# A change to a kernel

A Trainium2 kernel in raw Bass. Each change is traced through the code before it is run; then its result is given, and at the end why.

## The inputs

From the reference program:

~~~python
D_MODEL = 1024
BATCH = 1
SEQ = 1024
DEPTH = 2
CHUNK = 64
N_META = 16
HEAD_DIM = 64
N_GROUPS = 4
GROUP_W = D_MODEL // N_GROUPS
MIX_W = N_GROUPS * GROUP_W
CONV_K = 3
SWA_HEADS = GROUP_W // HEAD_DIM
SWA_KV_HEADS = SWA_HEADS // 2
SWA_GQA = SWA_HEADS // SWA_KV_HEADS
SWA_WINDOW = 128
SWA_WIN_CHUNKS = SWA_WINDOW // CHUNK
ROPE_THETA = 500000.0
ROPE_DIMS = HEAD_DIM // 4
RET_HEADS = GROUP_W // HEAD_DIM
RET_THETA = 10000.0
RET_EPS = 1e-6
RWKV_HEADS = GROUP_W // HEAD_DIM
DECAY_LORA = 32
A_LORA = 32
V_LORA = 32
G_LORA = 64
RWKV_GN_EPS = 64e-5
D_FF = 256 * round(8 * D_MODEL / 3 / 256)
LN_EPS = 1e-5
ALPHA = (2 * DEPTH) ** 0.25
BETA = (8 * DEPTH) ** -0.25
CONV_P = 3 * GROUP_W
SWA_P = SWA_HEADS * HEAD_DIM + 2 * SWA_KV_HEADS * HEAD_DIM
RET_P = 4 * GROUP_W
RWKV_SIZES = (GROUP_W, GROUP_W, GROUP_W, DECAY_LORA, A_LORA, G_LORA)
RWKV_P = sum(RWKV_SIZES)
IN_SIZES = (CONV_P, SWA_P, RET_P, RWKV_P)
IN_P = sum(IN_SIZES)
~~~

The reference program's inputs, by name, type and shape:

~~~text
x: float32 [1, 1024, 1024]
meta_tokens: float32 [16, 1024]
ln_in_g: float32 [1024]
ln_in_b: float32 [1024]
w_in: float32 [2, 1024, 3200]
conv_w: float32 [2, 3, 256]
swa_sinks: float32 [2, 4]
rwkv_mu: float32 [2, 896]
rwkv_w0: float32 [2, 256]
rwkv_w_up: float32 [2, 32, 256]
rwkv_a0: float32 [2, 256]
rwkv_a_up: float32 [2, 32, 256]
rwkv_g_up: float32 [2, 64, 256]
rwkv_k_k: float32 [2, 256]
rwkv_k_a: float32 [2, 256]
rwkv_r_k: float32 [2, 4, 64]
rwkv_gn_w: float32 [2, 256]
rwkv_gn_b: float32 [2, 256]
rwkv_v0: float32 [1, 256]
rwkv_v_down: float32 [1, 256, 32]
rwkv_v_up: float32 [1, 32, 256]
w_out: float32 [2, 1024, 1024]
ln1_g: float32 [2, 1024]
ln1_b: float32 [2, 1024]
ffn_w_up: float32 [2, 1024, 5632]
ffn_conv_w: float32 [2, 3, 5632]
ffn_w_down: float32 [2, 2816, 1024]
ln2_g: float32 [2, 1024]
ln2_b: float32 [2, 1024]
~~~

## The kernel

This version passes the check below. Parts that the changes do not touch are left out, as marked.

~~~python
from contextlib import ExitStack
import concourse.bass as bass
import numpy as np
from concourse import mybir
F32 = mybir.dt.float32
ALU = mybir.AluOpType
ACT = mybir.ActivationFunctionType
AX = mybir.AxisListType
DEPTH, D, META, SEQ = 2, 1024, 16, 1024
TOK = META + SEQ
P = 128
KD = D // P
D_FF = 2816
KF = D_FF // P
NUP = 2 * KF
HD = 64
ALPHA = (2 * DEPTH) ** 0.25
LN_EPS, RET_EPS, GN_EPS = 1e-5, 1e-6, 64e-5
DECAY_SCALE = float(np.exp(-0.5))
NEG = -1e30
SLOTS = 5
CHUNKS = [(0, META + 2 * P)] + [(META + 2 * P * c, 2 * P) for c in range(1, 4)]
NCH = len(CHUNKS)
CW = CHUNKS[0][1]
NU = DEPTH * NCH
NT = 1 + SEQ // P
TILES = [(0, META)] + [(META + P * j, P) for j in range(SEQ // P)]
def layer_of(u):
    return u // NCH
def chunk_of(u):
    return CHUNKS[u % NCH]
def tiles_of(u):
    c = u % NCH
    if c == 0:
        return [(0, 0, META), (1, META, P), (2, META + P, P)]
    return [(2 * c + 1, 0, P), (2 * c + 2, P, P)]
def nth_tile(u, j):
    return layer_of(u) * NT + j
def tiles_before(u):
    return nth_tile(u, tiles_of(u)[0][0])
IN_TILES = ["lo", "r0", "r1", "k0", "k1", "v0", "v1", "cc0", "cx0", "cb0", "cc1", "cx1", "cb1",
# ... lines 42 to 63 stand in the diff
        SMALL_PREV[_u, _name] = _last.get(SMALL_BANK[_name])
# ... lines 65 to 71 stand in the diff
            if u and m == 0:
                out.append((u - 1, "mean2"))
# ... lines 74 to 81 left out
BLOCKS = all_blocks()
AT = {key: i for i, key in enumerate(BLOCKS)}
# ... lines 84 to 86 left out
FREED = []
_n = [0, 0]
for _u, _name in BLOCKS:
# ... lines 90 to 104 left out
USES = all_uses()
# ... lines 106 to 112 left out
C_AT = {}
for _c, _s in C_SIZES.items():
    C_AT[_c] = sum(C_SIZES[m] for m in C_AT)
NC_COLS = sum(C_SIZES.values())
P_SIZES = dict(mu=7, w0=2, a0=2, v0=2, k_k=2, k_a=2, r_k=2, gn_w=2, gn_b=2, conv=6, ffn=3 * NUP, sink=4,
               up=256, vdown=64, vup=256, ln1=2 * KD, ln2=2 * KD)
P_AT = {}
for _c, _s in P_SIZES.items():
    P_AT[_c] = sum(P_SIZES[m] for m in P_AT)
NP_COLS = sum(P_SIZES.values())
# ... lines 123 to 131 left out
def alongside(main, *sides):
    for _ in main:
        for side in sides:
            next(side, None)
# ... lines 136 to 138 left out
def rest(*sides):
    live = list(sides)
    while live:
        live = [side for side in live if next(side, "ended") != "ended"]
def advance(program, steps):
    for _ in range(steps):
        next(program, None)
def chain(*programs):
    for program in programs:
        yield from program
def late(steps, program):
    for _ in range(steps):
        yield
    yield from program
def build(nc, x, meta, weights, params, ln_in, consts, tables, out):
    with ExitStack() as ctx:
        def sb(name, cols):
            return ctx.enter_context(nc.sbuf_tensor(name, [P, cols], F32))
        hT = sb("hT", KD * TOK)[:, :].rearrange("p (k t) -> p k t", k=KD)
        vfirst = sb("vfirst", 2 * TOK)[:, :].rearrange("p (k t) -> p k t", k=2)
# ... lines 159 to 171 left out
        sqsum, rstdT, meanT = sb("sqsum", CW), sb("rstdT", CW), sb("meanT", CW)
# ... lines 173 to 178 left out
        tab = sb("tab", 4 * CW)[:, :].rearrange("p (k t) -> p k t", k=4)
        con = sb("con", NC_COLS)
        par = sb("par", DEPTH * NP_COLS)
        small = sb("small", 300)
        ln_in_sb = sb("ln_in_cols", 2 * KD)
# ... lines 184 to 201 left out
        def c(name, n=None):
            a = C_AT[name]
            return con[:, a:a + (n or C_SIZES[name])]
        def pc(u, name, i=0):
            a = layer_of(u) * NP_COLS + P_AT[name] + i
            return par[:, a:a + 1]
# ... lines 208 to 210 left out
        def row(name, n, a=0):
            return rows[:, ROW[name], 2 + a:2 + a + n]
        def row2(name, n, a=0):
            return rows[:, ROW[name + "0"]:ROW[name + "0"] + 2, 2 + a:2 + a + n]
        def temp(name, n):
            return gT[:, TEMP[name], 0:n]
        def temp2(name, n):
            return gT[:, TEMP[name + "0"]:TEMP[name + "0"] + 2, 0:n]
        ident = c("ident")
        eps_ln, eps_ret, eps_gn = (con[:, C_AT["eps"] + i:C_AT["eps"] + i + 1] for i in range(3))
        psum = ctx.enter_context(nc.psum_tensor("psum", [P, 8, 512], F32))
        def bank(b):
            return psum[:, b, :]
        R0, R1, R2, R3, BX, BY = 2, 3, 4, 5, 6, 7
# ... lines 225 to 229 left out
        PCp = small_cols(36).rearrange("p (t c) -> p t c", t=2)
        ws1, ws2, ws3 = (small_cols(12) for _ in range(3))
        mx, nm, rsum, es, den, rden, sk4 = (small_cols(4) for _ in range(7))
        def sem(name):
            return ctx.enter_context(nc.semaphore(name))
        S = {name: sem(name) for name in (
# ... lines 236 to 239 left out
            "w_ttc", "w_lkv", "w_lkvc", "w_au", "w_auc", "w_get", "w_gt1", "w_gts", "w_ets", "w_fc", "w_z", "w_znew",
            "w_y", "w_yc", "w_cent", "w_sq", "w_ssq", "w_sd", "w_norm", "w_yT", "w_yTc", "w_mix",
# ... lines 242 to 248 stand in the diff
        s_out = [sem(f"out_done{i}") for i in range(2)]
        block = ctx.enter_context(nc.Block())
# ... lines 251 to 254 left out
        def load_input(j, eng):
            src = x[0, P * (j - 1):P * j, :] if j else meta
# ... lines 257 to 268 left out
        def _(sp):
            first = C_AT["first_end"]
# ... lines 271 to 274 left out
            for i, (l, which, u, name, q) in enumerate(USES):
                if i >= SLOTS:
                    _, _, u0, name0, q0 = USES[i - SLOTS]
                    if q0 is None or q0 in (10, 21):
                        sp.wait_ge(S["blk"], AT[u0, name0] + 1)
                    else:
                        sp.wait_ge(S["down_k"], 20 * u0 + q0 + (0 if q0 > 10 else 1))
                sp.dma_start(slots[:, i % SLOTS, :], weights[l, which]).then_inc(s_slot[i % SLOTS], 16)
                if i == 1:
                    sp.dma_start(par[:, 0:NP_COLS], params[0]).then_inc(S["in_par"], 16)
                if i == 2:
                    sp.dma_start(con[:, first:], consts[:, first:]).then_inc(S["in_con"], 16)
                if name == "lo":
                    t0, n = chunk_of(u)
                    if u:
                        sp.wait_ge(S["a_rope"], 3 * u)
                        sp.wait_ge(S["r_rope"], 4 * u)
                    sp.dma_start(tab[:, :, 0:n], tables[:, :, t0:t0 + n]).then_inc(S["tab_loaded"], 16)
                if 5 < i < 5 + NT - 2:
                    load_input(i - 3, sp)
                if i == 30:
                    sp.dma_start(par[:, NP_COLS:], params[1]).then_inc(S["in_par"], 16)
        @block.gpsimd
        def _(g):
# ... lines 299 to 331 left out
        def _(a):
            act = a.activation
            def evac(u, name, dst, func=ACT.Copy, bias=None, parts=P):
                i, n = AT[u, name], chunk_of(u)[1]
                a.wait_ge(S["blk"], i + 1)
                kw = {} if bias is None else dict(bias=bias[:parts])
                act(dst[:parts], psum[:parts, i % 2, :n], func, **kw).then_inc(S["evA"], 1)
            def input_tile(j):
                t0, n = TILES[j]
                a.wait_ge(S["in_mv"], j + 1)
                act(sd3[j % 3][:n], mv3[j % 3][:n, 1:2], ACT.Sqrt, bias=eps_ln[:n]).then_inc(S["in_sd"], 1)
# ... lines 343 to 349 stand in the diff
                yield
            def ln_squares(i):
                t0, n = chunk_of(i // 2)
# ... lines 353 to 358 left out
            def ln_affine(i):
                u, ph = divmod(i, 2)
                t0, n = chunk_of(u)
                gb = pcs(u, "ln2" if ph else "ln1")
                for m in range(KD):
                    a.wait_ge(S["ln_norm"], KD * i + m + 1)
                    act(hT[:, m, t0:t0 + n], hT[:, m, t0:t0 + n], ACT.Identity, bias=gb[:, KD + m:KD + m + 1],
                        scale=gb[:, m:m + 1]).then_inc(S["ln_hT"], 1)
            def small(u, name, dst, func=ACT.Copy, bias=None, parts=P):
                n = chunk_of(u)[1]
                a.wait_ge(S["small"], SMALL_AT[u, name] + 1)
                kw = {} if bias is None else dict(bias=bias[:parts])
                act(dst[:parts], psum[:parts, SMALL_BANK[name], :n], func, **kw).then_inc(S["smallA"], 1)
            def project(u):
                n, l = chunk_of(u)[1], layer_of(u)
                squares = ln_squares(2 * (u - 1)) if u else iter(())
                def feature(name):
                    i = AT[u, name]
                    a.wait_ge(S["blk"], i + 1)
                    act(last7[:, u % 2, MIXED.index(name):MIXED.index(name) + 1], psum[:, i % 2, n - 1:n], ACT.Copy)
                    act(row(name, n), psum[:, i % 2, :n], ACT.Copy).then_inc(S["evA"], 1)
                def fine():
                    return range(2 if u == 0 else 0)
                if u:
# ... lines 383 to 467 stand in the diff
                return act(y[:, :, 1], odd[:n, 0:128].rearrange("p (t k) -> p t k", t=2), ACT.Copy)
            def rwkv(u):
                for i, (j, off, n) in enumerate(tiles_of(u)):
                    nth, w = nth_tile(u, j), min(n, HD)
                    a.wait_ge(S["w_tr"], nth + 1)
                    act(BK[:n], bank(R0)[:n].rearrange("p (t m k) -> p t m k", t=2, m=2), ACT.Copy).then_inc(S["w_trc"], 1)
# ... lines 474 to 571 left out
            def ffn(u):
# ... lines 573 to 576 left out
                for f in range(NUP):
# ... lines 578 to 583 left out
                    act(buf[:, 2:2 + n], psum[:, i % 2, :n], ACT.Copy).then_inc(S["evA"], 1)
# ... lines 585 to 587 left out
                silu(KF - 1)
# ... lines 589 to 601 stand in the diff
                    rest(ln_squares(2 * u - 1))
                    evac(u - 1, "var2", rstdT[:, :chunk_of(u - 1)[1]], ACT.Sqrt, eps_ln)
# ... lines 604 to 620 left out
        def _(pe):
# ... lines 622 to 633 left out
            def feature(u, name, pairs, steps_after=()):
                i, n = AT[u, name], chunk_of(u)[1]
                bank_free(i)
                for k, (lhsT, rhs) in enumerate(pairs):
                    ins = mm(psum[:, i % 2, :n], lhsT, rhs, start=k == 0, stop=k == len(pairs) - 1)
                    if k in steps_after:
                        yield
                ins.then_inc(S["blk"], 1)
            def dense(u, name, src, steps_after=()):
                w = next_slot()
                yield from feature(u, name, [(w[:, k * P:(k + 1) * P], src[k]) for k in range(KD)], steps_after)
            def small(u, name, pairs, parts=P):
                prev, b, n = SMALL_PREV[u, name], SMALL_BANK[name], chunk_of(u)[1]
                if prev:
                    pe.wait_ge(S["smallV" if small_by_vector(prev) else "smallA"], SMALL_FREED[u, prev])
                for k, (lhsT, rhs) in enumerate(pairs):
                    ins = mm(psum[:parts, b, :n], lhsT, rhs, start=k == 0, stop=k == len(pairs) - 1)
                ins.then_inc(S["small"], 1)
            def h_of(u):
                t0, n = chunk_of(u)
                return [hT[:, k, t0:t0 + n] for k in range(KD)]
            def ln_mean(i):
                u, ph = divmod(i, 2)
                pe.wait_ge(S["dm_sum"], 7 * i + 7)
                rest(feature(u, f"mean{ph + 1}", [(c("mean"), xsum[:, i % 2, :chunk_of(u)[1]])]))
            def ln_var(i):
                u, ph = divmod(i, 2)
                pe.wait_ge(S["ln_sqs"], 7 * i + 7)
                rest(feature(u, f"var{ph + 1}", [(c("mean"), sqsum[:, :chunk_of(u)[1]])]))
            def input_tile(j):
                t0, n = TILES[j]
# ... lines 665 to 675 left out
                ins.then_inc(S["in_T"], 1)
                yield
            def project(u):
                n, h, l = chunk_of(u)[1], h_of(u), layer_of(u)
                a = l * NP_COLS
# ... lines 681 to 753 stand in the diff
                for i, (j, off, n) in enumerate(tiles_of(u)):
# ... lines 755 to 898 left out
                    pe.wait_ge(S["in_hT"], max(tiles[-1][0] + 1, 5))
# ... lines 900 to 983 left out
            def finish_tiles(u):
                for i, (uu, j, off) in enumerate(last_tiles()):
                    if uu == u:
# ... lines 987 to 991 left out
                        t0 = TILES[j][0]
# ... lines 993 to 998 left out
            def mixer_out(u):
                n = chunk_of(u)[1]
                nt = len(tiles_of(u))
                pe.wait_ge(S["conv"], 2 * u + 2)
# ... lines 1003 to 1008 stand in the diff
                        ln_mean(2 * u - 1)
# ... lines 1010 to 1032 left out
            pe.wait_ge(S["in_first"], 32)
            rest(*(input_tile(j) for j in range(3)))
            pe.wait_ge(S["in_con"], 16)
# ... lines 1036 to 1042 stand in the diff
                if u + 1 < NU:
                    if u + 1 == NCH:
                        pe.wait_ge(S["in_par"], 32)
# ... lines 1046 to 1056 left out
        def _(v):
            tt, ts, stt = v.tensor_tensor, v.tensor_scalar, v.scalar_tensor_tensor
            done = [0]
            def step(ins):
                ins.then_inc(S["vec"], 1)
                done[0] += 1
                return done[0]
            def after(k):
                v.wait_ge(S["vec"], k)
            def read_out(u, name):
                v.wait_ge(S["evA"], FREED[AT[u, name]])
            def input_tile(j):
                t0, n = TILES[j]
# ... lines 1070 to 1075 left out
                v.bn_aggr(mv3[j % 3][:n], bn3[j % 3][:n, 0:12]).then_inc(S["in_mv"], 1)
                yield
                v.wait_ge(S["in_sd"], j + 1)
                k = step(v.reciprocal(rstd3[j % 3][:n], sd3[j % 3][:n]))
                after(k)
# ... lines 1081 to 1086 stand in the diff
                x, xs = hT[:, m, t0:t0 + n], xsum[:, inst % 2, :n]
                v.wait_ge(S["blk"], i + 1)
                stt(x, x, ALPHA, psum[:, i % 2, :n], ALU.mult, ALU.add).then_inc(S["evV"], 1)
# ... lines 1090 to 1095 left out
            def ln_center(inst):
                u, ph = divmod(inst, 2)
                t0, n = chunk_of(u)
                i = AT[u, f"mean{ph + 1}"]
                v.wait_ge(S["blk"], i + 1)
                v.tensor_copy(meanT[:, :n], psum[:, i % 2, :n]).then_inc(S["evV"], 1)
# ... lines 1102 to 1124 left out
            def project(u):
# ... lines 1126 to 1145 left out
                def key_scale(ct, k):
                    v.wait_ge(S["mixed"], k)
                    ts(row(f"q{ct}", n), row(f"k{ct}", n), pc(u, "k_k", ct), None, ALU.mult).then_inc(S["kx"], 1)
                def short_conv(ct):
# ... lines 1150 to 1161 left out
                    for tap in (1, 0):
                        after(k)
# ... lines 1164 to 1295 stand in the diff
                v.wait_ge(S["a_rope"], 3 * u + 3)
                k = step(v.tensor_copy(kbuf[:, :, KPAD:], temp("sk", n)[:, first:].rearrange("p (b s) -> p b s", b=2)))
                if c0:
                    k = step(v.tensor_copy(kbuf[:, :, 0:META], temp("sk", n)[:, None, 0:META].broadcast_to([P, 2, META])))
                after(k)
# ... lines 1301 to 1306 stand in the diff
                for i, (j, off, n) in enumerate(tiles):
# ... lines 1308 to 1463 left out
            def finish_tiles(u):
                for i, (uu, j, off) in enumerate(last_tiles()):
                    if uu == u:
                        v.wait_ge(S["end_T"], 2 * i + 2)
                        if i >= 2:
                            v.wait_ge(s_out[i % 2], 16 * (i // 2))
                        v.tensor_copy(obuf[:, i % 2, 512:1024], bank(BY)).then_inc(S["end_v"], 1)
# ... lines 1471 to 1476 stand in the diff
                    advance(program, 3)
                rest(program)
# ... lines 1479 to 1510 left out
            v.wait_ge(S["init"], 5)
            rest(*(input_tile(j) for j in range(3)))
            v.wait_ge(S["in_con"], 16)
# ... lines 1514 to 1520 stand in the diff
                if u + 1 < NU:
                    if u + 1 == NCH:
                        v.wait_ge(S["in_par"], 32)
# ... lines 1524 to 1533 left out
def constants():
    con = np.zeros((P, NC_COLS), np.float64)
# ... lines 1536 to 1555 left out
    lv = []
# ... lines 1557 to 1564 left out
    reset = np.ones((P, CW))
# ... lines 1566 to 1603 left out
        tag, ct = (name, 0) if name in ("lo", "sk", "sv") else (name[:-1], int(name[-1]))
# ... lines 1605 to 1613 left out
    up = a["ffn_w_up"].reshape(DEPTH, KD, P, 2, KF, P).transpose(0, 4, 3, 2, 1, 5)
# ... lines 1615 to 1638 left out
    con, tables = constants()
# ... lines 1640 to 1650 left out
~~~

## The check

Each version is built for the chip and then run in the instruction-level simulator with its race detector on. The run must end, and the outputs must be finite and agree with the reference within bounds. A version can fail by a data race, a semaphore race, a deadlock, NaN or inf, wrong values, a read of memory that it has not written, or a refusal by the build. The simulator fills memory that was never written with NaN and refuses most reads of bytes that still belong to an earlier tile.

## Change 1, to the kernel above

~~~diff
--- before.py
+++ after.py
@@ -42,22 +42,31 @@
             "rq0", "rq1", "rk0", "rk1", "rv0", "rv1", "rg0", "rg1", "sq0", "sq1", "sk", "sv"]
 N_IN = len(IN_TILES)
 UNIQUE = N_IN + KD + NUP + KF
+MIX_PART = ["lo", "r0", "r1", "k0", "k1", "v0", "v1"]
+RET_PART = ["rq0", "rq1", "rk0", "rk1", "rv0", "rv1", "rg0", "rg1"]
+CONV_PART = ["cc0", "cx0", "cb0", "cc1", "cx1", "cb1"]
+SWA_PART = ["sq0", "sq1", "sk", "sv"]
+def input_part(u):
+    return MIX_PART + ([] if u == 1 else RET_PART) + CONV_PART + SWA_PART
 def in_order(u):
-    mean, var = (["mean1"], ["var1"]) if u else ([], [])
-    return (["lo", "r0"] + mean + ["r1", "k0", "k1", "v0", "v1", "rq0", "rq1", "rk0"] + var
-            + ["rk1", "rv0", "rv1", "rg0", "rg1", "cc0", "cx0", "cb0", "cc1", "cx1", "cb1", "sq0", "sq1", "sk", "tq0", "sv",
-               "tq1", "tk"])
+    out = []
+    for i, name in enumerate(input_part(u)):
+        out += (["mean1"] if u and i == 2 else []) + (["var1"] if u and i == 10 else [])
+        out += ["tq0", "sv", "tq1", "tk"] if name == "sv" else [name]
+    return out
 SMALL_BANK = dict(lw0=2, la0=3, lg0=4, lw1=5, la1=6, lg1=7, ss0=2, ss1=3, lt=4, lv0=5, lv1=6, bo0=2, bo1=3,
                   pq0=6, pq1=7, pk0=4, pk1=5)
+EARLY = ("pq0", "pq1", "pk0", "pk1")
 def small_order(u):
-    return [name for name in SMALL_BANK if layer_of(u) or name not in ("lt", "lv0", "lv1")]
+    return [name for name in SMALL_BANK if (layer_of(u) or name not in ("lt", "lv0", "lv1"))
+            and not (u == 1 and name in EARLY)]
 def small_by_vector(name):
     return name[0] in "bp"
 SMALL_AT, SMALL_FREED, SMALL_PREV = {}, {}, {}
 _n = [0, 0]
-for _u in range(NU):
+for _u, _names in [(0, small_order(0)), (1, EARLY)] + [(_u, small_order(_u)) for _u in range(1, NU)]:
     _last = {}
-    for _name in small_order(_u):
+    for _name in _names:
         _n[small_by_vector(_name)] += 1
         SMALL_AT[_u, _name] = len(SMALL_AT)
         SMALL_FREED[_u, _name] = _n[small_by_vector(_name)]
@@ -65,7 +74,7 @@
         _last[SMALL_BANK[_name]] = _name
 RWKV_START, INPUT_START, SIDE_START = 12, 21, 40
 def all_blocks():
-    out = [(0, name) for name in in_order(0)]
+    out = [(0, name) for name in in_order(0)] + [(1, name) for name in RET_PART]
     for u in range(NU):
         for m in range(KD):
             out.append((u, f"out{m}"))
@@ -242,7 +251,7 @@
             "r_tr", "r_kc", "r_vc", "r_sc", "r_sm", "r_state", "r_o", "r_oc", "r_ssq", "r_sd", "r_mix",
             "a_kept", "a_window", "a_vt", "a_vtc", "a_sc", "a_scm", "a_max", "a_exp", "a_es", "a_pn", "a_pt", "a_ptc",
             "a_oT", "a_mix",
-            "in_first", "in_con", "in_par", "in_bn", "in_mv", "in_sd", "in_rstd", "in_norm", "in_T", "in_hT", "init",
+            "in_first", "in_con", "in_par", "in_bn", "in_mv", "in_sd", "in_rstd", "in_norm", "in_T", "in_hT", "in_hT_v", "init",
             "tab_loaded", "end_T", "end_a", "end_v")}
         s_slot = [sem(f"slot{i}_loaded") for i in range(SLOTS)]
         s_x = [sem(f"in_x{j}") for j in range(NT)]
@@ -343,7 +352,7 @@
                 yield
                 a.wait_ge(S["in_T"], j + 1)
                 b = R0 + 2 * j if j < 3 else BX
-                for k in range(KD):
+                for k in range(0, KD, 2 if j < 3 else 1):
                     ins = act(hT[:, k, t0:t0 + n], bank(b + k // 4)[:, (k % 4) * P:(k % 4) * P + n], ACT.Identity,
                               bias=ln_in_sb[:, KD + k:KD + k + 1], scale=ln_in_sb[:, k:k + 1])
                 ins.then_inc(S["in_hT"], 1)
@@ -383,85 +392,65 @@
                     a.wait_ge(S["w_mix"], 2 * u)
                     a.wait_ge(S["r_mix"], u)
                 a.wait_ge(S["halo7"], u + 1)
-                feature("lo")
-                yield
-                feature("r0")
-                yield
-                a.wait_ge(S["mixed"], 7 * u + 1)
-                act(row("lo", n)[0:32], row("lo", n)[0:32], ACT.Tanh).then_inc(S["lo_act"], 1)
-                act(row("lo", n)[64:128], row("lo", n)[64:128], ACT.Sigmoid).then_inc(S["lo_act"], 1)
-                feature("r1")
-                advance(squares, 2)
-                yield
-                feature("k0")
-                for ct in range(2):
-                    small(u, f"lw{ct}", temp(f"s{ct}", n), ACT.Sigmoid, pc(u, "w0", ct))
-                    small(u, f"la{ct}", temp(f"la{ct}", n), ACT.Sigmoid, pc(u, "a0", ct))
-                    small(u, f"lg{ct}", row(f"lg{ct}", n))
-                advance(squares, 2)
-                yield
-                feature("k1")
-                a.wait_ge(S["kx"], 2 * u + 1)
-                act(temp("m60", n), row("q0", n), ACT.Square).then_inc(S["ksq"], 1)
-                advance(squares, 2)
-                yield
-                feature("v0")
-                a.wait_ge(S["kx"], 2 * u + 2)
-                act(temp("m61", n), row("q1", n), ACT.Square).then_inc(S["ksq"], 1)
-                advance(squares, 2)
-                yield
-                feature("v1")
-                small(u, "ss0", temp("m70", n), ACT.Sqrt)
-                small(u, "ss1", temp("m71", n), ACT.Sqrt)
-                rest(squares)
-                yield
-                evac(u, "rq0", row("rq0", n))
-                if l:
-                    small(u, "lt", temp("lt", n), parts=32)
-                yield
-                evac(u, "rq1", row("rq1", n))
-                for ct in range(2 if l else 0):
-                    small(u, f"lv{ct}", temp(f"lv{ct}", n), ACT.Sigmoid, pc(u, "v0", ct))
-                yield
-                evac(u, "rk0", row("rk0", n))
-                a.wait_ge(S["cum"], 2 * u + 2)
-                act(temp2("m7", n), temp2("m6", n), ACT.Exp, scale=-DECAY_SCALE).then_inc(S["dexp"], 1)
-                act(temp2("s", n), temp2("m6", n), ACT.Exp, scale=DECAY_SCALE).then_inc(S["dexp"], 1)
-                yield
-                if u:
-                    evac(u - 1, "var1", rstdT[:, :chunk_of(u - 1)[1]], ACT.Sqrt, eps_ln)
-                evac(u, "rk1", row("rk1", n))
-                yield
-                evac(u, "rv0", row("rv0", n))
-                yield
-                for name, dst, func in (("rv1", row("rv1", n), ACT.Copy), ("rg0", row("rg0", n), ACT.Silu),
-                                        ("rg1", row("rg1", n), ACT.Silu)):
-                    for _ in fine():
-                        yield
-                    evac(u, name, dst, func)
-                    yield
-                if u:
-                    ln_affine(2 * (u - 1))
-                for name in ("cc0", "cx0", "cb0", "cc1", "cx1", "cb1"):
-                    for _ in fine():
-                        yield
-                    evac(u, name, temp(name, n))
-                    yield
-                for name, dst in (("sq0", row("sq0", n)), ("sq1", row("sq1", n)), ("sk", temp("sk", n))):
-                    for _ in fine():
-                        yield
-                    evac(u, name, dst)
-                    yield
-                for _ in fine():
-                    yield
+                for i, name in enumerate(input_part(u)):
+                    if u == 0 and i >= RWKV_START:
+                        yield
+                        yield
+                    if i == 2:
+                        a.wait_ge(S["mixed"], 7 * u + 1)
+                        act(row("lo", n)[0:32], row("lo", n)[0:32], ACT.Tanh).then_inc(S["lo_act"], 1)
+                        act(row("lo", n)[64:128], row("lo", n)[64:128], ACT.Sigmoid).then_inc(S["lo_act"], 1)
+                    if u and i == 10:
+                        evac(u - 1, "var1", rstdT[:, :chunk_of(u - 1)[1]], ACT.Sqrt, eps_ln)
+                    if name in MIX_PART:
+                        feature(name)
+                    elif name == "sv":
+                        values(u)
+                    elif name in ("rg0", "rg1"):
+                        evac(u, name, row(name, n), ACT.Silu)
+                    else:
+                        evac(u, name, temp(name, n) if name in CONV_PART or name == "sk" else row(name, n))
+                    if i == 3:
+                        for ct in range(2):
+                            small(u, f"lw{ct}", temp(f"s{ct}", n), ACT.Sigmoid, pc(u, "w0", ct))
+                            small(u, f"la{ct}", temp(f"la{ct}", n), ACT.Sigmoid, pc(u, "a0", ct))
+                            small(u, f"lg{ct}", row(f"lg{ct}", n))
+                    if i in (4, 5):
+                        a.wait_ge(S["kx"], 2 * u + i - 3)
+                        act(temp(f"m6{i - 4}", n), row(f"q{i - 4}", n), ACT.Square).then_inc(S["ksq"], 1)
+                    if i == 6:
+                        small(u, "ss0", temp("m70", n), ACT.Sqrt)
+                        small(u, "ss1", temp("m71", n), ACT.Sqrt)
+                    advance(squares, 2 if 2 <= i < 6 else 8 if i == 6 else 0)
+                    if l and i == 7:
+                        small(u, "lt", temp("lt", n), parts=32)
+                    if l and i == 8:
+                        for ct in range(2):
+                            small(u, f"lv{ct}", temp(f"lv{ct}", n), ACT.Sigmoid, pc(u, "v0", ct))
+                    if i == 9:
+                        a.wait_ge(S["cum"], 2 * u + 2)
+                        act(temp2("m7", n), temp2("m6", n), ACT.Exp, scale=-DECAY_SCALE).then_inc(S["dexp"], 1)
+                        act(temp2("s", n), temp2("m6", n), ACT.Exp, scale=DECAY_SCALE).then_inc(S["dexp"], 1)
+                    if u and i == 14:
+                        ln_affine(2 * (u - 1))
+                    yield
+                yield
+            def values(u):
+                n = chunk_of(u)[1]
                 i, first = AT[u, "sv"], n - 2 * P
                 a.wait_ge(S["a_kept"], u + 1)
                 a.wait_ge(S["blk"], i + 1)
                 if first:
                     act(vbuf[:, :, 0:META], psum[:, i % 2, None, 0:META].broadcast_to([P, 2, META]), ACT.Copy)
                 act(vbuf[:, :, KPAD:], psum[:, i % 2, first:n].rearrange("p (b s) -> p b s", b=2), ACT.Copy).then_inc(S["evA"], 1)
-                yield
-                yield
+            def project_retention(u):
+                n = chunk_of(u)[1]
+                a.wait_ge(S["r_mix"], u)
+                for name in RET_PART:
+                    yield
+                    yield
+                    evac(u, name, row(name, n), ACT.Silu if name[1] == "g" else ACT.Copy)
+                    yield
             def heads_out(Y, i, n, even, odd):
                 y = Y[:n, i * 256:(i + 1) * 256].rearrange("p (t h k) -> p t h k", t=2, h=2)
                 act(y[:, :, 0], even[:n, 0:128].rearrange("p (t k) -> p t k", t=2), ACT.Copy)
@@ -589,13 +578,13 @@
                 for q in range(KF):
                     yield
             a.wait_ge(S["in_first"], 32)
+            rest(*(input_tile(j) for j in range(3)))
             a.wait_ge(S["in_par"], 16)
-            rest(*(input_tile(j) for j in range(3)))
             a.wait_ge(S["in_con"], 16)
             a.wait_ge(S["halo7"], 1)
             w_next, s_next = late(RWKV_START, rwkv(0)), chain(
                 late(INPUT_START, input_tile(3)), input_tile(4), late(SIDE_START - INPUT_START - 4, side(0)))
-            alongside(project(0), w_next, s_next)
+            alongside(chain(project(0), project_retention(1)), w_next, s_next)
             rest(w_next, s_next)
             for u in range(NU):
                 if u:
@@ -681,73 +670,58 @@
                 up = par[:, a + P_AT["up"]:a + P_AT["up"] + 256]
                 vdown = par[:, a + P_AT["vdown"]:a + P_AT["vdown"] + 64]
                 vup = par[:, a + P_AT["vup"]:a + P_AT["vup"] + 256]
-                def part(name):
-                    yield from dense(u, name, h)
-                def fine(name):
-                    yield from dense(u, name, h, (2, 5) if u == 0 else ())
                 if l == 0:
                     pe.wait_ge(S["in_hT"], tiles_of(u)[-1][0] + 1)
+                    if u == 0:
+                        pe.wait_ge(S["in_hT_v"], 3)
                 else:
                     pe.wait_ge(S["ln_hT"], KD * (2 * (u - NCH) + 2))
-                yield from part("lo")
-                yield
-                yield from part("r0")
-                yield
-                if u:
-                    ln_mean(2 * (u - 1))
-                yield from part("r1")
-                yield
-                yield from part("k0")
-                pe.wait_ge(S["lo_act"], 2 * u + 2)
-                for ct in range(2):
-                    for tag, base, rank in (("lw", 0, 32), ("la", 32, 32), ("lg", 64, 64)):
-                        small(u, f"{tag}{ct}", [(up[base:base + rank, ct * P:(ct + 1) * P], row("lo", n)[base:base + rank])])
-                yield
-                yield from part("k1")
-                yield
-                yield from part("v0")
-                yield
-                yield from part("v1")
-                pe.wait_ge(S["ksq"], 2 * u + 2)
-                for ct in range(2):
-                    small(u, f"ss{ct}", [(c("ones"), temp(f"m6{ct}", n))])
-                yield
-                yield from part("rq0")
-                if l:
-                    pe.wait_ge(S["mixed"], 7 * u + 7)
-                    small(u, "lt", [(vdown[:, 32 * ct:32 * ct + 32], row(f"v{ct}", n)) for ct in range(2)], parts=32)
-                yield
-                yield from part("rq1")
-                if l:
-                    pe.wait_ge(S["smallA"], SMALL_FREED[u, "lt"])
-                    for ct in range(2):
-                        small(u, f"lv{ct}", [(vup[0:32, ct * P:(ct + 1) * P], temp("lt", n)[0:32])])
-                yield
-                yield from part("rk0")
-                yield
-                if u:
-                    ln_var(2 * (u - 1))
-                yield from part("rk1")
-                pe.wait_ge(S["rkp"], 2 * u + 2)
-                for ct in range(2):
-                    small(u, f"bo{ct}", [(c("ones"), temp(f"la{ct}", n))])
-                yield
-                yield from part("rv0")
-                pe.wait_ge(S["evA"], FREED[AT[u, "rk1"]])
-                for name in ("rq0", "rq1", "rk0", "rk1"):
-                    small(u, "p" + name[1:], [(c("permR"), row(name, n))])
-                yield
-                for name in ("rv1", "rg0", "rg1", "cc0", "cx0", "cb0", "cc1", "cx1", "cb1", "sq0", "sq1", "sk"):
-                    yield from fine(name)
-                    yield
-                pe.wait_ge(S["evA"], FREED[AT[u, "sq1"]])
-                rest(feature(u, "tq0", [(c("permS"), row("sq0", n))]))
-                yield from fine("sv")
-                yield
+                for i, name in enumerate(input_part(u)):
+                    if u and i == 2:
+                        ln_mean(2 * (u - 1))
+                    if u and i == 10:
+                        ln_var(2 * (u - 1))
+                    if name == "sv":
+                        pe.wait_ge(S["evA"], FREED[AT[u, "sq1"]])
+                        rest(feature(u, "tq0", [(c("permS"), row("sq0", n))]))
+                    yield from dense(u, name, h, (2, 5) if u == 0 and i >= RWKV_START else ())
+                    if i == 3:
+                        pe.wait_ge(S["lo_act"], 2 * u + 2)
+                        for ct in range(2):
+                            for tag, base, rank in (("lw", 0, 32), ("la", 32, 32), ("lg", 64, 64)):
+                                small(u, f"{tag}{ct}",
+                                      [(up[base:base + rank, ct * P:(ct + 1) * P], row("lo", n)[base:base + rank])])
+                    if i == 6:
+                        pe.wait_ge(S["ksq"], 2 * u + 2)
+                        for ct in range(2):
+                            small(u, f"ss{ct}", [(c("ones"), temp(f"m6{ct}", n))])
+                    if l and i == 7:
+                        pe.wait_ge(S["mixed"], 7 * u + 7)
+                        small(u, "lt", [(vdown[:, 32 * ct:32 * ct + 32], row(f"v{ct}", n)) for ct in range(2)], parts=32)
+                    if l and i == 8:
+                        pe.wait_ge(S["smallA"], SMALL_FREED[u, "lt"])
+                        for ct in range(2):
+                            small(u, f"lv{ct}", [(vup[0:32, ct * P:(ct + 1) * P], temp("lt", n)[0:32])])
+                    if i == 10:
+                        pe.wait_ge(S["rkp"], 2 * u + 2)
+                        for ct in range(2):
+                            small(u, f"bo{ct}", [(c("ones"), temp(f"la{ct}", n))])
+                    if name == "rv0":
+                        rotations(u)
+                    yield
                 pe.wait_ge(S["evA"], FREED[AT[u, "sk"]])
                 rest(feature(u, "tq1", [(c("permS"), row("sq1", n))]))
                 rest(feature(u, "tk", [(c("permS"), temp("sk", n))]))
                 yield
+            def rotations(u):
+                pe.wait_ge(S["evA"], FREED[AT[u, "rk1"]])
+                for name in ("rq0", "rq1", "rk0", "rk1"):
+                    small(u, "p" + name[1:], [(c("permR"), row(name, chunk_of(u)[1]))])
+            def project_retention(u):
+                pe.wait_ge(S["in_hT"], tiles_of(u)[-1][0] + 1)
+                for name in RET_PART:
+                    yield from dense(u, name, h_of(u), (2, 5))
+                    yield
             def rwkv(u):
                 first = 1 + ROW["lo"]
                 pe.wait_ge(S["smallV"], SMALL_FREED[u, "bo1"])
@@ -1003,6 +977,8 @@
                 pe.wait_ge(S["w_mix"], 2 * u + 2)
                 pe.wait_ge(S["r_mix"], u + 1)
                 pe.wait_ge(S["a_mix"], tiles_before(u) + nt)
+                if u == 0:
+                    rotations(1)
                 for m in range(KD):
                     rest(dense(u, f"out{m}", [mixT[:, k, :n] for k in range(KD)]))
                     if u and m == 0:
@@ -1036,7 +1012,7 @@
             pe.wait_ge(S["in_par"], 16)
             w_next, s_next = late(RWKV_START, rwkv(0)), chain(
                 late(INPUT_START, input_tile(3)), input_tile(4), late(SIDE_START - INPUT_START - 4, side(0)))
-            alongside(project(0), w_next, s_next)
+            alongside(chain(project(0), project_retention(1)), w_next, s_next)
             rest(w_next, s_next)
             for u in range(NU):
                 mixer_out(u)
@@ -1081,6 +1057,13 @@
                 v.wait_ge(S["in_mv"], j + 1)
                 ts(xin, xin, mv3[j % 3][:n, 0:1], rstd3[j % 3][:n], ALU.subtract, ALU.mult).then_inc(S["in_norm"], 1)
                 yield
+                if j < 3:
+                    v.wait_ge(S["in_first"], 32)
+                    v.wait_ge(S["in_T"], j + 1)
+                    for k in range(1, KD, 2):
+                        ins = ts(hT[:, k, t0:t0 + n], bank(R0 + 2 * j + k // 4)[:, (k % 4) * P:(k % 4) * P + n],
+                                 ln_in_sb[:, k:k + 1], ln_in_sb[:, KD + k:KD + k + 1], ALU.mult, ALU.add)
+                    ins.then_inc(S["in_hT_v"], 1)
             def residual(u, m, ph):
                 t0, n = chunk_of(u)
                 i, inst = AT[u, f"dn{m}" if ph else f"out{m}"], 2 * u + ph
@@ -1164,132 +1147,101 @@
                         k = step(stt(y, prod[:, tap:tap + n], pc(u, "conv", 3 * ct + tap), y, ALU.mult, ALU.add))
                     after(k)
                     tt(y, y, temp(f"cb{ct}", n), ALU.mult).then_inc(S["conv"], 1)
-                def fine():
-                    return range(2 if u == 0 else 0)
-                def product_out(name):
-                    v.wait_ge(S["small"], SMALL_AT[u, name] + 1)
-                    return psum[:, SMALL_BANK[name], :n]
-                def rotate(i, src, perm, table, freed):
-                    p_ = temp(f"p{i % 2}", n)
-                    k = step(tt(src, src, tab[:, table, :n], ALU.mult))
-                    tt(p_, perm, tab[:, table + 1, :n], ALU.mult).then_inc(S[freed], 1)
-                    after(k)
-                    return p_
-                mix("lo")
-                yield
-                mix("r0")
-                yield
-                mix("r1")
-                advance(center, 2)
-                yield
-                key_scale(0, mix("k0"))
-                advance(center, 2)
-                yield
-                key_scale(1, mix("k1"))
-                advance(center, 2)
-                yield
-                mix("v0")
-                advance(center, 2)
-                yield
-                mix("v1")
-                rest(center)
-                yield
                 r_, k_, q_, b_, a_, s_, m6, m7 = (
                     [get(f"{name}{ct}", n) for ct in range(2)] for get, name in (
                         (row, "r"), (row, "k"), (row, "q"), (row, "b"), (temp, "la"), (temp, "s"), (temp, "m6"), (temp, "m7")))
-                v.wait_ge(S["smallA"], SMALL_FREED[u, "ss1"])
-                v.wait_ge(S["mixed"], 7 * u + 7)
-                for ct in range(2):
-                    k = step(ts(m7[ct], m7[ct], 1e-12, None, ALU.max))
-                after(k)
-                for ct in range(2):
-                    step(v.reciprocal(m7[ct], m7[ct]))
-                    k = step(ts(m6[ct], a_[ct], 1.0, pc(u, "k_a", ct), ALU.subtract, ALU.mult))
-                after(k)
-                for ct in range(2):
-                    step(tt(q_[ct], q_[ct], m7[ct], ALU.mult))
-                    k = step(stt(k_[ct], m6[ct], 1.0, k_[ct], ALU.add, ALU.mult))
-                after(k)
-                reset = con[:, C_AT["reset"] + META - first:C_AT["reset"] + META - first + n]
-                for ct in range(2):
-                    k = step(stt(b_[ct], q_[ct], -1.0, a_[ct], ALU.mult, ALU.mult))
-                    v.tensor_tensor_scan(m6[ct], reset, s_[ct], 0.0, ALU.mult, ALU.add).then_inc(S["cum"], 1)
-                after(k)
-                for ct in range(2):
-                    stt(a_[ct], r_[ct], pc(u, "r_k", ct), k_[ct], ALU.mult, ALU.mult).then_inc(S["rkp"], 1)
-                yield
-                yield
-                if l:
-                    v.wait_ge(S["smallA"], SMALL_FREED[u, "lv1"])
-                    d = [temp(f"d{ct}", n) for ct in range(2)]
-                    val = [row(f"v{ct}", n) for ct in range(2)]
+                def chain_a():
+                    v.wait_ge(S["smallA"], SMALL_FREED[u, "ss1"])
+                    v.wait_ge(S["mixed"], 7 * u + 7)
                     for ct in range(2):
-                        k = step(tt(d[ct], vfirst[:, ct, t0:t0 + n], val[ct], ALU.subtract))
+                        k = step(ts(m7[ct], m7[ct], 1e-12, None, ALU.max))
                     after(k)
                     for ct in range(2):
-                        k = step(tt(d[ct], d[ct], temp(f"lv{ct}", n), ALU.mult))
+                        step(v.reciprocal(m7[ct], m7[ct]))
+                        k = step(ts(m6[ct], a_[ct], 1.0, pc(u, "k_a", ct), ALU.subtract, ALU.mult))
                     after(k)
                     for ct in range(2):
-                        k = step(tt(val[ct], val[ct], d[ct], ALU.add))
-                else:
-                    k = step(v.tensor_copy(vfirst[:, :, t0:t0 + n], row2("v", n)))
-                after(k)
-                yield
-                v.wait_ge(S["dexp"], 2 * u + 2)
-                v.wait_ge(S["rkp"], 2 * u + 2)
-                m72, s2, k2, b2, r2 = temp2("m7", n), temp2("s", n), row2("k", n), row2("b", n), row2("r", n)
-                if c0:
-                    step(v.tensor_copy(PCp[:, :, 1], m72[:, :, META - 1]))
-                base = 2 + 4 * (u % NCH)
-                step(v.tensor_copy(PCp[:, :, base:base + 4], m72[:, :, first + HD - 1::HD]))
-                step(tt(r2, r2, m72, ALU.mult))
-                step(tt(k2, k2, s2, ALU.mult))
-                step(tt(b2, b2, s2, ALU.mult))
-                for ct in range(2):
+                        step(tt(q_[ct], q_[ct], m7[ct], ALU.mult))
+                        k = step(stt(k_[ct], m6[ct], 1.0, k_[ct], ALU.add, ALU.mult))
+                    after(k)
+                    reset = con[:, C_AT["reset"] + META - first:C_AT["reset"] + META - first + n]
+                    for ct in range(2):
+                        k = step(stt(b_[ct], q_[ct], -1.0, a_[ct], ALU.mult, ALU.mult))
+                        v.tensor_tensor_scan(m6[ct], reset, s_[ct], 0.0, ALU.mult, ALU.add).then_inc(S["cum"], 1)
+                    after(k)
+                    for ct in range(2):
+                        stt(a_[ct], r_[ct], pc(u, "r_k", ct), k_[ct], ALU.mult, ALU.mult).then_inc(S["rkp"], 1)
+                def values_mix():
+                    if l:
+                        v.wait_ge(S["smallA"], SMALL_FREED[u, "lv1"])
+                        d = [temp(f"d{ct}", n) for ct in range(2)]
+                        val = [row(f"v{ct}", n) for ct in range(2)]
+                        for ct in range(2):
+                            k = step(tt(d[ct], vfirst[:, ct, t0:t0 + n], val[ct], ALU.subtract))
+                        after(k)
+                        for ct in range(2):
+                            k = step(tt(d[ct], d[ct], temp(f"lv{ct}", n), ALU.mult))
+                        after(k)
+                        for ct in range(2):
+                            k = step(tt(val[ct], val[ct], d[ct], ALU.add))
+                    else:
+                        k = step(v.tensor_copy(vfirst[:, :, t0:t0 + n], row2("v", n)))
+                    after(k)
+                def chain_b():
+                    v.wait_ge(S["dexp"], 2 * u + 2)
+                    v.wait_ge(S["rkp"], 2 * u + 2)
+                    m72, s2, k2, b2, r2 = temp2("m7", n), temp2("s", n), row2("k", n), row2("b", n), row2("r", n)
                     if c0:
-                        step(tt(q_[ct][:, 1:META], q_[ct][:, 1:META], m7[ct][:, 0:META - 1], ALU.mult))
-                    qv = q_[ct][:, first:].rearrange("p (c s) -> p c s", s=HD)
-                    mv = m7[ct][:, first:].rearrange("p (c s) -> p c s", s=HD)
-                    k = step(tt(qv[:, :, 1:], qv[:, :, 1:], mv[:, :, :HD - 1], ALU.mult))
-                after(k)
-                for ct in range(2):
-                    tt(row(f"bo{ct}", n), product_out(f"bo{ct}"), row(f"v{ct}", n), ALU.mult).then_inc(S["smallV"], 1)
-                yield
-                v.wait_ge(S["tab_loaded"], 16 * (u + 1))
-                qd = c("qdec").rearrange("p (t s) -> p t s", t=2)
-                for i, name in enumerate(["rq0", "rq1", "rk0", "rk1"]):
-                    p_ = rotate(i, row(name, n), product_out("p" + name[1:]), 0, "smallV")
-                    v.wait_ge(S["smallV"], SMALL_FREED[u, "p" + name[1:]])
-                    tt(row(name, n), row(name, n), p_, ALU.add).then_inc(S["r_rope"], 1)
-                    if i < 2:
-                        v.wait_ge(S["r_rope"], 4 * u + i + 1)
+                        step(v.tensor_copy(PCp[:, :, 1], m72[:, :, META - 1]))
+                    base = 2 + 4 * (u % NCH)
+                    step(v.tensor_copy(PCp[:, :, base:base + 4], m72[:, :, first + HD - 1::HD]))
+                    step(tt(r2, r2, m72, ALU.mult))
+                    step(tt(k2, k2, s2, ALU.mult))
+                    step(tt(b2, b2, s2, ALU.mult))
+                    for ct in range(2):
                         if c0:
-                            step(tt(row(f"qd{i}", META), row(name, META), qd[:, i, 0:META], ALU.mult))
-                        tt(row(f"qd{i}", n - first, first).rearrange("p (c s) -> p c s", s=P),
-                           row(name, n - first, first).rearrange("p (c s) -> p c s", s=P),
-                           qd[:, i, None, :].broadcast_to([P, 2, P]), ALU.mult).then_inc(S["r_qd"], 1)
-                yield
-                if u:
-                    ln_normalize(2 * (u - 1))
-                for name in ("rv1", "rg0", "rg1", "cc0", "cx0", "cb0", "cc1", "cx1", "cb1", "sq0", "sq1", "sk"):
-                    for _ in fine():
-                        yield
+                            step(tt(q_[ct][:, 1:META], q_[ct][:, 1:META], m7[ct][:, 0:META - 1], ALU.mult))
+                        qv = q_[ct][:, first:].rearrange("p (c s) -> p c s", s=HD)
+                        mv = m7[ct][:, first:].rearrange("p (c s) -> p c s", s=HD)
+                        k = step(tt(qv[:, :, 1:], qv[:, :, 1:], mv[:, :, :HD - 1], ALU.mult))
+                    after(k)
+                    for ct in range(2):
+                        tt(row(f"bo{ct}", n), product_out(u, f"bo{ct}"), row(f"v{ct}", n), ALU.mult).then_inc(S["smallV"], 1)
+                def rotate_swa(i, src, name):
+                    b = AT[u, name]
+                    v.wait_ge(S["blk"], b + 1)
+                    p_ = rotate(u, i, src, psum[:, b % 2, :n], 2, "evV")
+                    v.wait_ge(S["evV"], FREED[b])
+                    tt(src, src, p_, ALU.add).then_inc(S["a_rope"], 1)
+                for i, name in enumerate(input_part(u)):
+                    if u == 0 and i >= RWKV_START:
+                        yield
+                        yield
+                    if i == 2:
+                        advance(center, 1)
+                    if name in MIX_PART:
+                        k = mix(name)
+                        if name[0] == "k":
+                            key_scale(int(name[1]), k)
+                    advance(center, 1 if i == 2 else 2 if 2 < i < 6 else KD if i == 6 else 0)
+                    if i == 7:
+                        chain_a()
+                    if i == 9:
+                        values_mix()
+                    if i == 10:
+                        chain_b()
+                    if name == "rv0":
+                        rotations(u)
+                    if u and i == 12:
+                        ln_normalize(2 * (u - 1))
                     if name in ("cb0", "cb1"):
                         short_conv(int(name[2]))
                     if name == "sq0":
                         v.tensor_copy(kbuf[:, 0, META:KPAD], kbuf[:, 1, WIN - HD:])
                         v.tensor_copy(vbuf[:, 0, META:KPAD], vbuf[:, 1, WIN - HD:]).then_inc(S["a_kept"], 1)
-                    yield
-                def rotate_swa(i, src, name):
-                    b = AT[u, name]
-                    v.wait_ge(S["blk"], b + 1)
-                    p_ = rotate(i, src, psum[:, b % 2, :n], 2, "evV")
-                    v.wait_ge(S["evV"], FREED[b])
-                    tt(src, src, p_, ALU.add).then_inc(S["a_rope"], 1)
-                for _ in fine():
-                    yield
-                rotate_swa(0, row("sq0", n), "tq0")
-                yield
+                    if name == "sv":
+                        rotate_swa(0, row("sq0", n), "tq0")
+                    yield
                 rotate_swa(1, row("sq1", n), "tq1")
                 rotate_swa(2, temp("sk", n), "tk")
                 read_out(u, "sv")
@@ -1301,6 +1253,37 @@
                 v.tensor_copy(kbuf[:, 1, META:KPAD], kbuf[:, 0, WIN - HD:])
                 v.tensor_copy(vbuf[:, 1, META:KPAD], vbuf[:, 0, WIN - HD:]).then_inc(S["a_window"], 1)
                 yield
+            def product_out(u, name):
+                v.wait_ge(S["small"], SMALL_AT[u, name] + 1)
+                return psum[:, SMALL_BANK[name], :chunk_of(u)[1]]
+            def rotate(u, i, src, perm, table, freed):
+                n = chunk_of(u)[1]
+                p_ = temp(f"p{i % 2}", n)
+                k = step(tt(src, src, tab[:, table, :n], ALU.mult))
+                tt(p_, perm, tab[:, table + 1, :n], ALU.mult).then_inc(S[freed], 1)
+                after(k)
+                return p_
+            def rotations(u):
+                n, c0 = chunk_of(u)[1], u % NCH == 0
+                first = META if c0 else 0
+                v.wait_ge(S["tab_loaded"], 16 * (u + 1))
+                qd = c("qdec").rearrange("p (t s) -> p t s", t=2)
+                for i, name in enumerate(["rq0", "rq1", "rk0", "rk1"]):
+                    p_ = rotate(u, i, row(name, n), product_out(u, "p" + name[1:]), 0, "smallV")
+                    v.wait_ge(S["smallV"], SMALL_FREED[u, "p" + name[1:]])
+                    tt(row(name, n), row(name, n), p_, ALU.add).then_inc(S["r_rope"], 1)
+                    if i < 2:
+                        v.wait_ge(S["r_rope"], 4 * u + i + 1)
+                        if c0:
+                            step(tt(row(f"qd{i}", META), row(name, META), qd[:, i, 0:META], ALU.mult))
+                        tt(row(f"qd{i}", n - first, first).rearrange("p (c s) -> p c s", s=P),
+                           row(name, n - first, first).rearrange("p (c s) -> p c s", s=P),
+                           qd[:, i, None, :].broadcast_to([P, 2, P]), ALU.mult).then_inc(S["r_qd"], 1)
+            def project_retention(u):
+                for _ in RET_PART:
+                    yield
+                    yield
+                    yield
             def rwkv(u):
                 tiles = tiles_of(u)
                 nt = len(tiles)
@@ -1471,6 +1454,8 @@
                         yield
                         yield
             def mixer_out(u):
+                if u == 0:
+                    rotations(1)
                 program = later_norm(2 * u - 1) if u else iter(())
                 for m in range(KD):
                     residual(u, m, 0)
@@ -1514,7 +1499,7 @@
             v.wait_ge(S["in_par"], 16)
             w_next, s_next = late(RWKV_START, rwkv(0)), chain(
                 late(INPUT_START, input_tile(3)), input_tile(4), late(SIDE_START - INPUT_START - 4, side(0)))
-            alongside(project(0), w_next, s_next)
+            alongside(chain(project(0), project_retention(1)), w_next, s_next)
             rest(w_next, s_next)
             for u in range(NU):
                 mixer_out(u)
~~~

### Trace

1. Hunks in order.
- Tables: `input_part(u)` drops `RET_PART` for u=1. `small_order(1)` drops `EARLY`, and the `SMALL_AT` walk gains (1, EARLY) after unit 0. `all_blocks` puts the eight (1, RET_PART) blocks after `in_order(0)`.
- Semaphores: `in_hT_v` added.
- Scalar `input_tile`: for j<3 only even k.
- Scalar `project` folded into a loop; `values(u)` and `project_retention(u)` added (rows rq..rg, waits `r_mix`, `blk`).
- Scalar start: `in_par` wait moved after `input_tile`; main program becomes `chain(project(0), project_retention(1))`.
- PE `project` folded; `rotations` and `project_retention` added; `rotations(1)` in `mixer_out(0)` before the out tiles (banks 6, 7, 4, 5).
- PE start: the same chain.
- Vector `input_tile`: odd k for j<3, PSUM to `hT`.
- Vector `project` folded; `product_out`, `rotate`, `rotations` (`tab`, `tab_loaded`, `smallV`, `r_rope`, `r_qd`) and an empty `project_retention`.
- Vector `mixer_out(0)` begins with `rotations(1)`; the start gets the chain.

2. Step counts of the three generators. For u=0 there are 7+8+6+4 = 25 names. Scalar: i=0..11 yield once (12), i=12..24 yield three times (39), and one last yield: 52. PE: `steps_after` (2, 5) plus a yield gives 3 for i>=12, and the tail adds 1: 52. Vector: 12+39+1 = 52. `project_retention` is 8*3 = 24 on each. The engines stay aligned.

3. Order of `in_order`. For u=0, mean1 and var1 are absent, and the tail is sq0, sq1, sk, tq0, sv, tq1, tk as before. For u=2, mean1 falls before index 2 (r1) and var1 before index 10 (rk1), as before. For u=1, index 7 is cc0 and index 10 is cc1; PE calls `ln_var` before index 10 and scalar evacuates var1 before index 10. These agree with the table.

4. Are the split input-tile writes safe? Scalar writes k=0,2,4,6 and Vector k=1,3,5,7 of `hT`, disjoint columns. Both read banks R0+2j and R0+2j+1 after `in_T`. For j=0, k=0 on Scalar and k=1 on Vector read bank 2 in all partitions, possibly at once. The Trainium skill's PSUM page says that two engines in the same bank and quadrant collide, reads against reads included. Nothing printed orders the two reads, so on silicon this is a hazard. Whether the simulator's race detector flags two reads is not shown by any printed line; this stays open. `v.wait_ge(S["in_first"], 32)` covers `ln_in_sb`, and PE waits `in_hT_v` 3, matching three increments.

5. Small products. `SMALL_PREV` for (1, EARLY) starts from an empty `_last`. pq0, pq1, pk0 and pk1 use banks 6, 7, 4 and 5, all different, so none waits on another. PE reaches them after `w_mix`, `r_mix` and `a_mix` for unit 0. The Vector increments of `smallV` come in table order: bo0, bo1, the four products of unit 0, then the four of unit 1. The counts close.

6. Scalar `project_retention(1)` waits `r_mix` 1 on main step 53. By then `s_next` has had 52 calls, about 12 of them inside `side(0)` if the input tiles take 4 steps. Does `side(0)` finish retention in those? The body of `side` is left out, so this cannot be settled from the printed lines.

7. `rotations(1)` on Vector. Its first instruction is `v.wait_ge(S["tab_loaded"], 16 * (u + 1))`, which is 32 for u=1. Who makes the second increment of 16? The SP loop does it: `if name == "lo":` then `sp.dma_start(tab[:, :, 0:n], ...).then_inc(S["tab_loaded"], 16)`. It happens once per unit, on the use named "lo". The first gives 16 (u=0), the second comes with (1, "lo"). The diff leaves SP untouched, and the retention blocks of unit 1 that were moved forward contain no "lo".

8. Where is (1, "lo") in SP's order? Weight slots are used in turn, so `USES` follows PE's consumption. PE consumes the retention tiles of unit 1, then out0..out7 in `mixer_out(0)`, and only in the later `project(1)` the tile lo. So at least the eight out tiles precede it. Before issuing the lo weights SP must pass the wait on `USES[i - SLOTS]`, with SLOTS = 5. With lo directly after out7, the fifth use before it is out3, so SP waits for `blk` to reach `AT[0, "out3"] + 1`. Were anything more between out7 and lo, the awaited use would be later still. SP issues in program order, so the tab load sits behind that wait.

9. Can PE complete out3? `feature` calls `bank_free(i)` and writes `psum[:, i % 2, :n]`, so two blocks can be outstanding. The out blocks are evacuated by Vector: `residual` has `stt(x, x, ALPHA, psum[:, i % 2, :n], ...).then_inc(S["evV"], 1)`. PE can write out0 and out1. out2 takes out0's bank and needs the evacuation in `residual(0, 0, 0)`; out3 comes after it.

10. Does Vector issue `residual(0, 0, 0)` before the tab wait? In the new `mixer_out`, `if u == 0: rotations(1)` stands ahead of `for m in range(KD): residual(u, m, 0)`. Vector is an in-order stream, so it issues no residual until `tab_loaded` reaches 32. The cycle is:
- Vector holds at `tab_loaded` >= 32;
- SP holds at `blk` >= AT(0, out2)+1 before the weights of out7, and so before those of (1, lo) and the tab load;
- PE holds at out2 for the evacuation of out0;
- that evacuation follows Vector's wait.
Could SP run ahead through spare slots? At this point it can hold five uses, out0..out4, and with out0 and out1 complete it reaches out5 and out6. out7 waits for out2 and lo for out3. The load is not reached.

11. Did the old code avoid this? Rotations of unit 1 ran inside `project(1)`, after (1, "lo") had been consumed and all eight residuals of unit 0 issued, so the tab load could always arrive. The change moves the read ahead of the load's place in SP's stream. The guards on overwriting `tab` (`a_rope` 3, `r_rope` 4) are met by unit 0 and are not the obstacle.

12. Remaining places. `chain_a`, `values_mix` and `chain_b` keep their `after` calls and waits. For u=1, `values_mix` takes the l=0 branch. `rotate` keeps `after(k)` before the sum.

13. Weighing. The cycle of step 10 rests on printed waits and holds on every schedule. The `r_mix` question of step 6, if it failed, would also be a hang. The shared-bank reads of step 4 are possible on some schedules and would be met earlier if the detector counts them. The forecast is a hang in `mixer_out(0)`, with Vector waiting for the table of unit 1.

Verdict before the run: it deadlocks (chance of passing: 5 in 100).

### Result

The version failed with a data race.

~~~text
PsumBankConflict: PSUM bank conflict (core 0): DVE READ(psum) and the earlier Activation READ(psum) both use PSUM bank 2, partitions 0-31, and nothing orders them: the earlier instruction is Activation instruction #5 and engine DVE is only synchronized with Activation instructions through #3.
Prior Instruction I-1820 : ACT Activation out=[dt.float32@hT_set+2080:[[8320, 128], [1, 16]]] in=[dt.float32@psum_set+1280:[[4096, 128], [1, 16]], dt.float32@ln_in_cols_set+10:[[16, 128], [1, 1]], dt.float32@ln_in_cols_set+2:[[16, 128], [1, 1]], 0] func=ActivationFunctionType.Identity 
Current Instruction I-19938 : DVE TensorScalarPtr wait:S[in_T]>=1 out=[dt.float32@hT_set+1040:[[8320, 128], [1, 16]]] in=[dt.float32@psum_set+1152:[[4096, 128], [1, 16]], dt.float32@ln_in_cols_set+1:[[16, 128], [1, 1]], dt.float32@ln_in_cols_set+9:[[16, 128], [1, 1]]] op0=AluOpType.mult reverse0=False op1=AluOpType.add reverse1=False apply_transpose=False is_tensor_scalar_addr=False is_scalar_tensor_tensor=False is_tensor_tensor_scan=False negate_second_output=False 
~~~

## Trying a fix

Step 4 names the fault: Activation's k=2 read (hT+2080) and DVE's k=1 read (hT+1040) share bank 2. Give each engine one bank for j=0, 1, 2. Step 10's printed cycle hides behind it; unit 1's table must load with "rg1", ahead of the out tiles.

~~~diff
--- before.py
+++ after.py
@@ -294,5 +294,5 @@
                 if i == 2:
                     sp.dma_start(con[:, first:], consts[:, first:]).then_inc(S["in_con"], 16)
-                if name == "lo":
+                if name == ("rg1" if u == 1 else "lo"):
                     t0, n = chunk_of(u)
                     if u:
@@ -353,5 +353,5 @@
                 a.wait_ge(S["in_T"], j + 1)
                 b = R0 + 2 * j if j < 3 else BX
-                for k in range(0, KD, 2 if j < 3 else 1):
+                for k in range(KD // 2 if j < 3 else KD):
                     ins = act(hT[:, k, t0:t0 + n], bank(b + k // 4)[:, (k % 4) * P:(k % 4) * P + n], ACT.Identity,
                               bias=ln_in_sb[:, KD + k:KD + k + 1], scale=ln_in_sb[:, k:k + 1])
@@ -1061,5 +1061,5 @@
                     v.wait_ge(S["in_first"], 32)
                     v.wait_ge(S["in_T"], j + 1)
-                    for k in range(1, KD, 2):
+                    for k in range(KD // 2, KD):
                         ins = ts(hT[:, k, t0:t0 + n], bank(R0 + 2 * j + k // 4)[:, (k % 4) * P:(k % 4) * P + n],
                                  ln_in_sb[:, k:k + 1], ln_in_sb[:, KD + k:KD + k + 1], ALU.mult, ALU.add)
~~~

Scalar now reads only bank R0+2j and Vector only R0+2j+1, still four columns of hT each with unchanged counts. The second table load waits for a_rope 3 and r_rope 4, both owed by unit 0 alone, so rotations(1) can pass before any residual. It likely rests on USES following BLOCKS. The main risk is step 6: Scalar waits for r_mix 1 before later steps of side(0), whose body is left out. Chance of passing: 72 in 100.

The patched version passed the check.

The pass shows no bank conflict and no hang left in the simulator; the patched version was not run on a chip. The patch cures the fault: both engines still share the affine, four `k` each, with no wait added. The table hunk was not tested alone, so the run does not prove that the cycle would have hung. That `USES` follows `BLOCKS` was a guess at left-out lines, flagged as likely.

## Why change 1 failed

The deciding rule is in the message and in the Trainium skill's PSUM page: two engines in one bank and quadrant at once collide, reads against reads included. Both engines wait for `in_T`, but neither waits for the other's reads. Before the change Scalar alone applied the affine from these banks in `input_tile`, and the wait for `in_T` kept it behind PE's writes.

A chip would be harmed when the reads overlap: the page reports error 1004 and mostly wrong data for colliding readers.

For the table, a load must stand in SP's stream ahead of any weights whose slot is freed only by work that waits for that load.

The trace in hindsight. Step 4 found the place and the rule but left it open: "Whether the simulator's race detector flags two reads is not shown by any printed line". The check lists a race detector, and the PSUM page counts read against read as a collision, so the unordered pair was enough for a verdict. Step 4's example is a true pair in bank 2; the message names another pair of that bank. Step 13 then ranked the hang above a fault that stands in the very first input tile, long before `mixer_out(0)`, and weighed the collision by schedules. An overlap does depend on the schedule, but the missing order does not, and the detector goes by the order.

The cycle of steps 7 to 10 agrees with the printed waits, but it also rests on the order of `USES`, whose lines are left out, so step 13 went too far in resting it on printed waits alone. It was not run: the failing version stopped before it. The patched version does not have it, since unit 1's table load is issued at "rg1", before the out tiles. Step 6's `r_mix` question did not end in a hang in the patched version, which leaves those lines alone.

To carry over. When a change splits one tile's PSUM reads between two engines, compute the bank of every index on each side; disjoint columns do not help, and two unordered reads of one bank and quadrant by different engines can collide on a chip and fail this check.
